# A change to a kernel

A Trainium2 kernel in Tile. Each change is traced through the code before it is run; then its result is given, and at the end why.

## The inputs

From the reference program:

~~~python
D_MODEL = 1024
BATCH = 1
SEQ = 128
DEPTH = 2
DEC_BATCH = 1
DEC_SEQ = 1024
PAST_LEN = 256
F32 = jnp.float32
GRID_W = 64
N_HEADS = 8
N_KV = 2
HEAD_DIM = 64
Q_GROUP = N_HEADS // N_KV
ATT_WIDTH = N_HEADS * HEAD_DIM
KV_WIDTH = N_KV * HEAD_DIM
ROPE_AXIS_DIM = HEAD_DIM // 2
ROPE_THETA = 10000.0
Q_BLOCK = 128
SC_WIDTH = D_MODEL - ATT_WIDTH
CONV_WIDTH = 3
C_HEADS = 8
C_DK = D_MODEL // C_HEADS
C_DV = D_MODEL // C_HEADS
C_WIDTH = C_HEADS * C_DK
CHUNK = 32
D_FF = 2816
N_ATTN_LAYERS = (DEPTH + 1) // 2
N_REC_LAYERS = DEPTH // 2
EVEN_IN_WIDTH = ATT_WIDTH + 2 * KV_WIDTH + 3 * SC_WIDTH
EVEN_SPLITS = (ATT_WIDTH, ATT_WIDTH + KV_WIDTH, ATT_WIDTH + 2 * KV_WIDTH,
               ATT_WIDTH + 2 * KV_WIDTH + SC_WIDTH, ATT_WIDTH + 2 * KV_WIDTH + 2 * SC_WIDTH)
ALPHA = (2 * DEPTH) ** 0.25
BETA = (8 * DEPTH) ** -0.25
EPS = 1e-6
kernel_name = 'hybrid_diffusion_prefix_trunk_step'
_drawn_inputs = setup_inputs
def setup_inputs(seed: int = 0) -> dict:
    key = jax.random.key(seed)
    ks = jax.random.split(key, 25)
    def nrm(idx, shape, scale):
        return jax.random.normal(ks[idx], shape, F32) * scale
    d_in = D_MODEL ** -0.5
    return {
        'x_prompt': nrm(0, (BATCH, SEQ, D_MODEL), 1.0),
        'x_sample': nrm(1, (DEC_BATCH, DEC_SEQ, D_MODEL), 1.0),
        'cache_k': nrm(2, (DEC_BATCH, N_ATTN_LAYERS, PAST_LEN, N_KV, HEAD_DIM), 1.0),
        'cache_v': nrm(3, (DEC_BATCH, N_ATTN_LAYERS, PAST_LEN, N_KV, HEAD_DIM), 1.0),
        'state_hgrn': nrm(4, (DEC_BATCH, N_REC_LAYERS, 2, C_HEADS, C_DK, C_DV), 0.5),
        'c': nrm(5, (DEC_BATCH, D_MODEL), 1.0),
        'c_ctx': nrm(6, (D_MODEL,), 1.0),
        'w_mod': nrm(7, (DEPTH, D_MODEL, 6 * D_MODEL), 0.5 * d_in),
        'b_mod': nrm(8, (DEPTH, 6 * D_MODEL), 0.02),
        'ln1_g': 1.0 + nrm(9, (DEPTH, D_MODEL), 0.02),
        'ln1_b': nrm(10, (DEPTH, D_MODEL), 0.02),
        'ln2_g': 1.0 + nrm(11, (DEPTH, D_MODEL), 0.02),
        'ln2_b': nrm(12, (DEPTH, D_MODEL), 0.02),
        'attn_w_in': nrm(13, (N_ATTN_LAYERS, D_MODEL, EVEN_IN_WIDTH), d_in),
        'attn_q_gain': 1.0 + nrm(14, (N_ATTN_LAYERS, HEAD_DIM), 0.02),
        'attn_k_gain': 1.0 + nrm(15, (N_ATTN_LAYERS, HEAD_DIM), 0.02),
        'sconv_w': nrm(16, (N_ATTN_LAYERS, CONV_WIDTH, SC_WIDTH), CONV_WIDTH ** -0.5),
        'attn_w_out': nrm(17, (N_ATTN_LAYERS, ATT_WIDTH + SC_WIDTH, D_MODEL), (ATT_WIDTH + SC_WIDTH) ** -0.5 * BETA),
        'hgrn_w_in': nrm(18, (N_REC_LAYERS, D_MODEL, 5 * C_WIDTH), d_in),
        'hgrn_lb_logits': nrm(19, (DEPTH, 2, C_WIDTH), 0.5),
        'hgrn_norm_g': 1.0 + nrm(20, (N_REC_LAYERS, C_DV), 0.02),
        'hgrn_w_out': nrm(21, (N_REC_LAYERS, C_WIDTH, D_MODEL), C_WIDTH ** -0.5 * BETA),
        'ffn_w_up': nrm(22, (DEPTH, D_MODEL, 2 * D_FF), d_in),
        'ffn_conv_w': nrm(23, (DEPTH, CONV_WIDTH, 2 * D_FF), CONV_WIDTH ** -0.5),
        'ffn_w_down': nrm(24, (DEPTH, D_FF, D_MODEL), D_FF ** -0.5 * BETA),
    }
def setup_inputs(seed=0):
    import zlib
    import numpy as np
    out = dict(_drawn_inputs(seed))
    spreads = {}
    factors = {'cache_k': 8.0,
     'cache_v': 8.0,
     'state_hgrn': 8.0,
     'attn_q_gain': 8.0,
     'attn_k_gain': 9.023,
     'hgrn_norm_g': 48.764}
    for name, (base, spread) in spreads.items():
        noise = np.random.default_rng([zlib.crc32(name.encode()), seed]).standard_normal(out[name].shape)
        drawn = base * np.exp(spread * noise) if base else spread * noise
        out[name] = jnp.asarray(drawn.astype(out[name].dtype))
    for name, factor in factors.items():
        out[name] = (out[name] * factor).astype(out[name].dtype)
    return out
~~~

## The kernel

This version passes the check below. Parts that the changes do not touch are left out, as marked.

~~~python
from contextlib import ExitStack
import numpy as np
import concourse.bass as bass
import concourse.tile as tile
from concourse import mybir
from concourse.masks import make_identity
F32 = mybir.dt.float32
F32R = mybir.dt.float32r
U8 = mybir.dt.uint8
I32 = mybir.dt.int32
AF = mybir.ActivationFunctionType
ALU = mybir.AluOpType
ET = mybir.EngineType
ALL = {ET.PE, ET.Activation, ET.Pool, ET.DVE, ET.SP}
AX = mybir.AxisListType
PSUM = bass.MemoryType.PSUM
P = 128
D = 1024
KT = 8
NT = 9
NTOK = 1152
FF = 2816
NF = 22
DEPTH = 2
ALPHA = float((2 * DEPTH) ** 0.25)
EPS = 1e-6
GRID_W = 64
HD = 64
PW = 1160
# ... lines 30 to 35 stand in the diff
    [(1, 768, 770, 384)],
]
FGROUPS = [[0, 1], [2, 3, 4, 5], [6, 7, 8, 9], [10, 11, 12, 13], [14, 15, 16, 17], [18, 19, 20, 21]]
def r32(ap):
    return ap.bitcast(F32)
def oidx(t):
    return 0 if t == 0 else 129 + 128 * (t - 1)
def hsegs(c, padded):
    return [(cond, h0 if padded else y0, n) for cond, y0, h0, n in GSEG[c]]
FILL = {"arrays": 2, "level": 4, "state": 2, "out": 4}
EARLY = 3
class Halves:
    def __init__(self, halves):
        self.halves = halves
    def ks(self, k, kk, c0, n):
        return self.halves[k // 4][:, k % 4:k % 4 + kk, c0:c0 + n]
    def k(self, k, c0, n):
        return self.halves[k // 4][:, k % 4, c0:c0 + n]
def build(tc, ins, outs, consts):
    nc = tc.nc
    ctx = ExitStack()
    mm = nc.tensor.matmul
    cst = ctx.enter_context(tc.tile_pool(name="cst", reuse_waits="tile", bufs=1))
    wp = ctx.enter_context(tc.tile_pool(name="wp", reuse_waits="tile", bufs=1))
    hp = ctx.enter_context(tc.tile_pool(name="hp", reuse_waits="tile", bufs=1))
    dp = ctx.enter_context(tc.tile_pool(name="dp", bufs=1, space=bass.MemoryType.DRAM))
    def mm3(ps, l, r, start, stop):
        mm(ps, l[0], r[0], start=start, stop=False)
        mm(ps, l[0], r[1], start=False, stop=False)
        mm(ps, l[1], r[0], start=False, stop=stop)
    def wraw(src, a, b, ring=None):
        pool, bufs = ring or (wp, 2)
        raw = pool.tile([P, 1024], F32, tag="wraw", bufs=bufs, name="wraw")
        nc.sync.dma_start(raw[:, :a * b].rearrange("p (a b) -> p a b", b=b), src)
        return raw, a, b
    def wsplit(raw, a, b, ring=None, eng=None):
        n = a * b
        pool, bufs = ring or (wp, 3)
        hi = pool.tile([P, 1024], F32R, tag="whi", bufs=bufs, name="whi")
        lo = pool.tile([P, 1024], F32R, tag="wlo", bufs=bufs, name="wlo")
        nc.scalar.activation(hi[:, :n], raw[:, :n], AF.Copy)
        (eng or nc.gpsimd).tensor_tensor(lo[:, :n], raw[:, :n], r32(hi[:, :n]), op=ALU.subtract)
        return (hi[:, :n].rearrange("p (a b) -> p a b", b=b),
                lo[:, :n].rearrange("p (a b) -> p a b", b=b))
    def wload(src, a, b, ring=None, eng=None):
        return wsplit(*wraw(src, a, b), ring, eng)
    def wcols(w, c0, n=P):
        return w[:, c0:c0 + n].rearrange("(k p) f -> p k f", p=P)
# ... lines 84 to 95 left out
    fcw = cst.tile([P, 264], F32, name="fcw")
    sil = cst.tile([P, 2, KT], F32, name="sil")
    mods = cst.tile([P, 2, 2, 48], F32, name="mods")
    s1 = cst.tile([P, 2, KT], F32, name="s1")
    hgb = cst.tile([P, 2, 2, 2, 2, KT], F32, name="hgb")
    lbc = cst.tile([P, 2, 16], F32, name="lbc")
    gd = [[dp.tile([2, D], F32, name=f"gd{l}{a}") for a in range(2)] for l in range(2)]
    def mod_col(l, cond, j, k):
        return mods[:, l, cond, j * KT + k:j * KT + k + 1]
    def mod_chunk(l, f0, psp, tag):
# ... lines 106 to 109 left out
        pending.append(finish)
    def mod_pieces(l, f0, psp, tag):
        wm = ins["w_mod"][l].rearrange("(k p) f -> p k f", p=P)
        raws = {}
        def load(a):
            raws[a] = accp.tile([P, 1024], F32, tag="mraw", bufs=2, name="mraw")
            nc.sync.dma_start(raws[a].rearrange("p (a b) -> p a b", b=512), wm[:, 2 * a:2 * a + 2, f0:f0 + 512])
        def compute(a):
            if a == 0:
                raws["acc"] = accp.tile([P, 2, 512], F32, tag="macc", bufs=mbufs, name="macc")
            acc, raw = raws["acc"], raws.pop(a)
# ... lines 121 to 128 left out
        def finish():
            c0 = f0 // P
# ... lines 131 to 140 left out
    def mod_finish(keep=0):
        while len(pending) > keep:
            pending.pop(0)()
    def gate_store(l, j):
        for cond in range(2):
            nc.sync.dma_start(gd[l][j // 3][cond].rearrange("(k p) -> p k", p=P), mods[:, l, cond, j * KT:(j + 1) * KT])
# ... lines 147 to 149 left out
    def new_h(padded=True):
        hT = tuple(Halves([hp.tile([P, 4, PW], F32R, tag=f"h{q}{a}", name=f"h{q}{a}") for a in range(2)])
# ... lines 152 to 167 left out
    def ln_stats(z, small, two=False):
        st = small.tile([P, 2, 6], F32, tag="bst", bufs=3, name="bst")
        mv = small.tile([P, 4], F32, tag="bmv", bufs=3, name="bmv")
        for hf in range(2):
# ... lines 172 to 183 left out
        nc.vector.scalar_tensor_tensor(z, p2, 1.0, z if other is None else other, op0=ALU.mult, op1=ALU.add,
                                       accum_out=mv[:, 0:1])
        nc.vector.tensor_scalar(mv[:, 1:2], mv[:, 0:1], -1.0 / D, None, op0=ALU.mult)
        nc.scalar.activation(p2 if junk is None else junk, z, AF.Square, bias=mv[:, 1:2], accum_out=mv[:, 2:3])
# ... lines 188 to 193 left out
    def affine_rows(pool, l, i):
        gb = pool.tile([P, 2, D], F32, tag="gb", name="gb")
        for a, name in enumerate(("ln2_g", "ln2_b") if i else ("ln1_g", "ln1_b")):
            nc.sync.dma_start(gb[:, a, :], ins[name][l].partition_broadcast(P))
        return gb
# ... lines 199 to 201 left out
    def ln_affine(xn, gb, out, dst, eng=None):
# ... lines 203 to 206 left out
    def ln_out(c, xns, l, i, bank, tmp, hT, segs, ks=range(0, KT, 2)):
        for k0 in ks:
            t2 = tmp()[:, :768].rearrange("p (a b) -> p a b", b=384)
# ... lines 210 to 224 left out
            for cond, h0, n in segs:
                hi = hT[0].ks(k0, 2, h0, n)
                lo = hT[1].ks(k0, 2, h0, n)
# ... lines 228 to 231 left out
    pu = qk.enter_context(tc.tile_pool(name="puA", reuse_waits="tile", bufs=1, space=PSUM))
    w_in = ins["attn_w_in"][0]
    hT = new_h()
    def bank(name):
        return pd.tile([P, 512], F32, tag="d", name=name)
    with ExitStack() as st:
        pd = st.enter_context(tc.tile_pool(name="pdS", reuse_waits="tile", bufs=5, space=PSUM))
        sp = st.enter_context(tc.tile_pool(name="sp", reuse_waits="tile", bufs=1))
# ... lines 240 to 249 left out
        ps = bank("psA")
# ... lines 251 to 259 left out
        def load_x(q):
            cols = slice(q * 256, (q + 1) * 256)
            xq.append(sp.tile([P, NT, 256], F32, tag="xq", bufs=3, name="xq"))
# ... lines 263 to 266 left out
        def modulation(b):
            parts = []
            for a in range(2):
                raw = sp.tile([P, 4, 2, P], F32, tag="mr", bufs=6, name="mr")
                for j in range(2):
                    nc.sync.dma_start(raw[:, :, j, :], wm[:, 4 * a:4 * a + 4, j, b * P:(b + 1) * P])
                hi = sp.tile([P, 4, 256], F32R, tag="mhi", bufs=4, name="mhi")
# ... lines 274 to 295 left out
            ht = sp.tile([P, NTOK], F32, tag="ht", bufs=2, name="ht")
# ... lines 297 to 327 left out
        ps = bank("psB")
        nc.tensor.transpose(ps[:, 0:P], rB, ident)
        nc.vector.tensor_copy(colB, ps[:, 0:P])
        ps = bank("psC")
# ... lines 332 to 349 left out
    av = ap.enter_context(tc.tile_pool(name="av", reuse_waits="tile", bufs=1))
# ... lines 351 to 358 left out
        ps = pu.tile([P, 3, 512], F32, tag="u", name="psu")
# ... lines 360 to 365 left out
    with ExitStack() as st:
        wk = st.enter_context(tc.tile_pool(name="wk", reuse_waits="tile", bufs=1))
        st.enter_context(qk)
        pus = [st.enter_context(tc.tile_pool(name="puA2", reuse_waits="tile", bufs=1, space=PSUM)), pu]
        pd = st.enter_context(tc.tile_pool(name="pdA", reuse_waits="tile", bufs=2, space=PSUM))
        def work(shape, tag, bufs=2):
# ... lines 372 to 381 left out
        for a, src in enumerate(("cache_k", "cache_v")):
# ... lines 383 to 472 left out
    sp_ = ap.enter_context(tc.tile_pool(name="scp", reuse_waits="tile", bufs=1))
    sc32 = sp_.tile([P, 4, SW], F32, name="sc32")
    with ExitStack() as st:
        wk = st.enter_context(tc.tile_pool(name="wkc", reuse_waits="tile", bufs=1))
        accp, mbufs = wk, 2
        pu = st.enter_context(tc.tile_pool(name="puC0", reuse_waits="tile", bufs=2, space=PSUM))
        pd = st.enter_context(tc.tile_pool(name="pdC0", reuse_waits="tile", bufs=2, space=PSUM))
# ... lines 480 to 487 left out
            pr = wk.tile([P, 3, IW], F32, tag="pr", bufs=1, name="pr")
# ... lines 489 to 503 left out
    with ExitStack() as st:
        at = st.enter_context(tc.tile_pool(name="at", reuse_waits="tile", bufs=1))
        pB = st.enter_context(tc.tile_pool(name="pB", reuse_waits="tile", bufs=8, space=PSUM))
        def bank(name):
            return pB.tile([P, 512], F32, tag="b", name=name)
# ... lines 509 to 515 left out
        steps = pieces
# ... lines 517 to 522 left out
            qs = wp.tile([P, 1024], F32, tag="wraw", bufs=2, name="qs").rearrange(
                "p (h a d) -> p h a d", a=2, d=HD)
# ... lines 525 to 607 left out
            PT = wp.tile([P, 1024], F32R, tag=("wlo", "whi")[turn["kt"] % 2], bufs=3, name="PT").rearrange(
                "p (a b) -> p a b", b=512)
            PTs[i] = PT
            if i % 5 == 5 - 1:
                p32 = wp.tile([P, 1024], F32, tag="wraw", bufs=2, name="p32")[:, :512]
# ... lines 613 to 693 left out
        for a, b in ((768, SW), (384, 768), (0, 384)):
            for j in range(4):
                hi = rhsb[0][:, j, a:b]
# ... lines 697 to 701 left out
    xd = [dp.tile([NTOK, D], F32, name=f"xd{n}") for n in range(2)]
    sd = [dp.tile([NF, P, SW], F32, name=f"sd{n}") for n in range(2)]
    xh = [dp.tile([NTOK, D], F32, name=f"xh{n}") for n in range(2)]
    ogd = dp.tile([8, P, NTOK], F32, name="ogd")
    ypool = {}
    def open_y(n):
        ypool["st"] = ExitStack()
        ypool["p"] = ypool["st"].enter_context(tc.tile_pool(name=f"yp{n}", reuse_waits="tile", bufs=1, side="right"))
    def new_y():
        return [ypool["p"].tile([P, D], F32, tag=f"y{t}", name=f"y{t}") for t in range(NT)]
    def cond_of(t):
        return 0 if t == 0 else 1
    def rows_of(x, t):
        return x[t * P:(t + 1) * P, :]
    def out_projection():
        wk = prj.enter_context(tc.tile_pool(name="wk3", reuse_waits="tile", bufs=1))
        pt_ = prj.enter_context(tc.tile_pool(name="ptB", reuse_waits="tile", bufs=2, space=PSUM))
        pd = prj.enter_context(tc.tile_pool(name="pdB", reuse_waits="tile", bufs=3, space=PSUM))
        ln_scales(0, 0)
        hT = rhsA
        w_out = ins["attn_w_out"][0]
        def w_unit(n):
            hf, kk = n // 4, n % 4
# ... lines 725 to 736 left out
        def tmp():
            return wk.tile([P, 768], F32, tag="ht", bufs=2, name="ht")
# ... lines 739 to 743 left out
        todo, pss = [], {}
        def products(t, hf):
            o = oidx(t)
            if hf == 0:
                pss[t] = pd.tile([P, 2, 512], F32, tag="d", name="psd")
            for k in range(KT):
                w = units[4 * hf + k // 2]
                mm3(pss[t][:, hf, :], (rhsA[0].k(k, o, P), rhsA[1].k(k, o, P)),
                    (w[0][:, k % 2, :], w[1][:, k % 2, :]), k == 0, k == KT - 1)
# ... lines 753 to 777 left out
    wpre = []
    def up_cols(l, n):
        return wcols(ins["ffn_w_up"][l], (n // 2 if n % 2 else NF + n // 2) * P), KT, P
    def ffn_raws(l):
        wpre.extend(wraw(*up_cols(l, n)) for n in range(2))
    def ffn_splits(l, n, eng=None):
        for _ in range(n):
            wpre.append(wsplit(*wpre.pop(0), eng=eng))
    def down_unit(l, u):
        w_dn = ins["ffn_w_down"][l].rearrange("(f p) d -> p f d", p=P)
        f0, hf = (0, u) if u < 2 else (2 + 4 * ((u - 2) // 4) + 2 * (u % 2), (u - 2) // 2 % 2)
        return w_dn[:, f0:f0 + 2, hf * 512:(hf + 1) * 512], 2, 512
    def ffn_up(l, hT, mod_list, xdst, steps, y, dw):
        with ExitStack() as st:
            fp = st.enter_context(tc.tile_pool(name=f"fp{l}", reuse_waits="tile", bufs=1))
            nonlocal accp, mbufs
            accp, mbufs = fp, 2
            pd = st.enter_context(tc.tile_pool(name=f"pdF{l}", reuse_waits="tile", bufs=2, space=PSUM))
            pu = st.enter_context(tc.tile_pool(name=f"puF{l}", reuse_waits="tile", bufs=2, space=PSUM))
            N = 2 * NF
            ws = {0: wpre.pop(0), 1: wpre.pop(0)}
            raws = {2: wraw(*up_cols(l, 2))}
            pss, cvs, pieces = {}, {}, []
            def bank():
                return pd.tile([P, 512], F32, tag="d", name="psl")
            def tmp():
                return fp.tile([P, 768], F32, tag="ht", bufs=2, name="ht")
            def products(n, order):
                if n not in pss:
                    pss[n] = pu.tile([P, 3, 512], F32, tag="u", name="psu")
                w, ps = ws[n], pss[n]
                for c, k in order:
                    a = c * OW
                    mm3(ps[:, c, :IW], (w[0][:, k, :], w[1][:, k, :]),
                        (hT[0].k(k, a, IW), hT[1].k(k, a, IW)), k == 0, k == KT - 1)
            def conv(n):
                ps, f = pss.pop(n), n // 2 if n % 2 else NF + n // 2
                t = fp.tile([P, SW], F32, tag="cv", bufs=4, name="cv")
                t3 = t.rearrange("p (a b) -> p a b", b=OW)
                cw = [fcw[:, l * 132 + q * 44 + f:l * 132 + q * 44 + f + 1] for q in range(3)]
                if n == N - 1:
                    last = fp.tile([P, 3, IW], F32, tag="last", name="last")
                    nc.scalar.activation(last, ps[:, :, :IW], AF.Copy)
                    ps = last
                nc.scalar.activation(t3, ps[:, :, 1:1 + OW], AF.Copy, scale=cw[1])
                nc.vector.scalar_tensor_tensor(t3, ps[:, :, 0:OW], cw[0], t3, op0=ALU.mult, op1=ALU.add)
                nc.vector.scalar_tensor_tensor(t3, ps[:, :, 2:2 + OW], cw[2], t3, op0=ALU.mult, op1=ALU.add)
                if n % 2 == 0:
                    nc.scalar.activation(t, t, AF.Silu)
                else:
                    nc.vector.tensor_tensor(t, t, cvs[n - 1], op=ALU.mult)
                cvs[n] = t
            def order(c):
                return [(c, k) for k in range(KT)]
            def store(n):
                if n > 0 and n % 2:
                    nc.sync.dma_start(sd[l][n // 2], cvs.pop(n))
                    cvs.pop(n - 1)
            def prepare(n):
                if n + 3 < N:
                    raws[n + 3] = wraw(*up_cols(l, n + 3))
                elif n + 3 - N < 2:
                    raws[n + 3] = wraw(*down_unit(l, n + 3 - N))
                if n + 2 < N:
                    ws[n + 2] = wsplit(*raws.pop(n + 2))
            def mods_ahead():
                for a in range(2):
                    if not pieces and mod_list:
                        fs = mod_pieces(*mod_list.pop(0), pd, "d")
                        pieces.extend([(fs, b) for b in range(4)])
                    if pieces:
                        fs, b = pieces.pop(0)
                        fs[0](b)
                        ready.append((fs, b))
            ready, ends = [], []
            gb = affine_rows(fp, l, 0)
            for n in range(N):
                while ends and ends[0][0] <= n - 2:
                    ends.pop(0)[1]()
                if n == 0:
                    for c in (2, 1, 0):
                        todo = steps.get(c - 1, [])
                        for x in range(2):
                            for kh in range(2):
                                products(x, order(c)[4 * kh:4 * kh + 4])
                                if todo:
                                    todo.pop(0)(bank, tmp)
                    nc.scalar.activation(gb, gb, AF.Copy, scale=ALPHA)
                elif n > 1:
                    products(n, order(2) + order(1) + order(0) if n < N - 1 else
                             [(c, 4 * kh + k) for kh in range(2) for c in (2, 1, 0) for k in range(4)])
                ws.pop(n)
                store(n - 2)
                if n == N - 1:
                    for u in range(2):
                        dws[u] = wsplit(*raws.pop(N + u))
                if n:
                    conv(n - 1)
                prepare(n)
                for fs, b in ready:
                    fs[1](b)
                    if b == 3:
                        ends.append((n, fs[2]))
                ready.clear()
                if 2 <= n <= 18 and n % 2 == 0:
                    t = NT - n // 2
                    residual(y[t], gb, (nc.gpsimd, nc.gpsimd))
                if 4 <= n <= 20 and n % 2 == 0:
                    t = NT + 1 - n // 2
                    nc.sync.dma_start(rows_of(xdst, t), y[t])
                if n >= 1:
                    mods_ahead()
                if n == 32:
                    gate_store(l, 5)
                if n == N - 4:
                    for a in range(2):
                        sraws.append(sraw(l, a, dw))
                if n == N - 1:
                    for f in range(2):
                        split_s(l, f, dw)
                if l == 0 and n == 20:
                    gate_store(1, 2)
            conv(N - 1)
            store(N - 1)
# ... lines 902 to 910 stand in the diff
        gi = next(i for i, grp in enumerate(FGROUPS) if f in grp)
        n, a = f - FGROUPS[gi][0], gi % 2
# ... lines 913 to 922 stand in the diff
            lp = st.enter_context(tc.tile_pool(name=f"lp{l}", reuse_waits="tile", bufs=1))
            pl = st.enter_context(tc.tile_pool(name=f"plF{l}", reuse_waits="tile", bufs=2, space=PSUM))
            su = st.enter_context(ExitStack())
            pd = su.enter_context(tc.tile_pool(name=f"pdD{l}", reuse_waits="tile", bufs=6, space=PSUM))
            y = new_y()
            NU = NF
            us, raws = dws, {}
            def split_unit(u):
                us[u] = wsplit(*raws.pop(u), (lp, 3) if u in (5, 6, 7, 8, 12, 13, 14, 18, 19, 20) else None)
            def raw_unit(u):
                if u < NU:
                    raws[u] = wraw(*down_unit(l, u))
            def lbank():
                return pl.tile([P, 512], F32, tag="l", name="psl")
            def x1_tile():
                return lp.tile([P, D], F32, tag="xx", bufs=2, name="x1")
            rows = lp.tile([P, 2, D], F32, name="rows")
            def products(ps, gi, t, units):
                o = oidx(t)
                s, m = parts[gi], len(FGROUPS[gi])
                for n in range(m):
                    w = us[units[n // 2]]
                    mm3(ps, (s[0].k(n, o, P), s[1].k(n, o, P)), (w[0][:, n % 2, :], w[1][:, n % 2, :]),
                        n == 0, n == m - 1)
            later, xxs, gb = [], {}, None
            def x1_pair(n):
                if n < 18:
                    xx = x1_tile()
# ... lines 951 to 960 stand in the diff
                    units = [hf] if gi == 0 else [4 * gi - 2 + 2 * hf, 4 * gi - 1 + 2 * hf]
                    nxt = [2, 3] if units == [1] else [] if gi == 0 else [units[0] + 2, units[0] + 3]
                    last = gi == len(FGROUPS) - 2
                    if last and hf:
                        nxt += [units[0] + 4]
                    for t in range(NT - 1, -1, -1):
                        ps = pd.tile([P, 512], F32, tag="d", name="psd")
                        products(ps, gi, t, units)
                        if gi == 0:
                            nc.scalar.activation(y[t][:, cols], ps, AF.Copy)
                        else:
                            nc.vector.tensor_tensor(y[t][:, cols], y[t][:, cols], ps, op=ALU.add)
                        if t in (8, 6, 3) and nxt:
                            u = nxt.pop(0)
                            split_unit(u)
                            raw_unit(u + 2)
                        if t in (7, 5, 4, 2) and nf < FGROUPS[gi + 1][-1] + 1 and (t > 3 or gi == 0):
                            if gi == 0 or nf < FGROUPS[gi + 1][0] + 2 * (hf + 1):
                                split_s(l, nf, dw)
                                nf += 1
                        if gi == 1 and t == 1 and hf == 0:
# ... lines 982 to 988 stand in the diff
                            n = 9 * hf + NT - 1 - t
                            if n % 2 == 0:
                                x1_pair(n + 2)
                            nc.gpsimd.tensor_tensor(yy, yy, rows[:, cond_of(t), cols], op=ALU.mult)
                            later.append((yy, xxs.pop(n)))
                            if len(later) > 2:
                                a, b = later.pop(0)
                                nc.vector.tensor_tensor(a, a, b, op=ALU.add)
            for a, b in later:
                nc.vector.tensor_tensor(a, a, b, op=ALU.add)
            su.close()
            pw = st.enter_context(tc.tile_pool(name=f"pwF{l}", reuse_waits="tile", bufs=3, space=PSUM))
            gi = len(FGROUPS) - 1
            todo, behind, end = [], [], None
            def settle(t):
# ... lines 1004 to 1008 left out
                behind = tail(t, y, gb, x1_tile, lbank, lp, todo)
            for t in range(NT - 1, -1, -1):
                ps = pw.tile([P, 2, 512], F32, tag="w", name="psw")
                products(ps[:, 0, :], gi, t, [NU - 4, NU - 3])
                if t == NT - 1:
# ... lines 1014 to 1016 left out
                if todo:
                    todo.pop(0)()
                products(ps[:, 1, :], gi, t, [NU - 2, NU - 1])
                if todo:
                    todo.pop(0)()
                p2 = ps.rearrange("p a b -> p (a b)")
                nc.vector.tensor_tensor(p2, p2, rows[:, cond_of(t), :], op=ALU.mult)
                end = ln_sums(y[t], p2, lp)
# ... lines 1025 to 1031 left out
    def tail0(t, y, gb, x1_tile, bank, lp, todo):
        if t == NT - 1:
            ln_scales(0, 1)
            state["h"] = tuple(Halves([hp.tile([P, 4, PW], F32R, tag=f"h{q}0", name=f"h{q}0"),
                                       parts[len(FGROUPS) - 1][q].halves[0]]) for q in range(2))
        if t % 3 == 0:
            c = t // 3
            fs = [lambda bank, tmp, k0=k0: ln_out(c, y[3 * c:3 * c + 3], 0, 1, bank, tmp, state["h"], hsegs(c, False),
                                                  (k0,)) for k0 in range(0, KT, 2)]
            def tmp():
                return lp.tile([P, 768], F32, tag="ht", bufs=2, name="ht")
            n = (0, 3, 4)[c]
            later0.extend(fs[n:])
            now = [lambda f=f: f(bank, tmp) for f in fs[:n]]
            if c:
                todo.append(lambda: None)
            now[2:2] = [lambda: None] * (c == 2)
            todo += now
        return []
    state = {}
    region = ExitStack()
    region.enter_context(tc.manual_schedule(engines=ALL))
    open_y(0)
    y = new_y()
    prj = ExitStack()
    steps = {0: out_projection()}
    prj.close()
    dwx = ExitStack()
    dw = dwx.enter_context(tc.tile_pool(name="dw", reuse_waits="tile", bufs=1))
    ffn_up(0, rhsA, mod_todo + [(1, f0) for f0 in range(512, 6144, 512)], xd[0], steps, y, dw)
    w_in = ins["hgrn_w_in"][0]
    def first_raw(n):
        w0.append(wraw(wcols(w_in, (0, 1024, 3072)[n]), KT, P))
# ... lines 1065 to 1071 left out
    hT = state["h"]
    gpx, gsx, psx = ExitStack(), ExitStack(), ExitStack()
    gp = gpx.enter_context(tc.tile_pool(name="gp", reuse_waits="tile", bufs=1))
    gs = gsx.enter_context(tc.tile_pool(name="gs", reuse_waits="tile", bufs=1))
    pm = psx.enter_context(tc.tile_pool(name="pmG", reuse_waits="tile", bufs=2, space=PSUM))
    pp = psx.enter_context(tc.tile_pool(name="ppG", reuse_waits="tile", bufs=2, space=PSUM))
    psc = psx.enter_context(tc.tile_pool(name="pscG", reuse_waits="tile", bufs=4, space=PSUM))
# ... lines 1079 to 1090 left out
        ps = pp.tile([P, 512], F32, tag="p", name="psp")
# ... lines 1092 to 1111 left out
    def t3(ap):
        return ap.rearrange("p (a b) -> p a b", b=P)
    class Head:
# ... lines 1115 to 1186 left out
        def level(self, lv, c):
# ... lines 1188 to 1192 left out
            for q3 in range(3):
                c0 = c * 384 + q3 * P
# ... lines 1195 to 1197 left out
            for half, arrs in ((0, slice(0, 2)), (1, slice(2, 4))):
                x = X[:, arrs, cols].rearrange("p a (n s r) -> p a n s r", s=2, r=hh)[:, :, :, half, :]
                eng = nc.vector if half else nc.gpsimd
# ... lines 1201 to 1274 left out
        hi, lo = (q.ks(a, n, c * 384, 384) for q in hT)
        nc.scalar.activation(hi, r32(lo), AF.Copy)
        eng.tensor_tensor(lo, r32(lo), r32(hi), op=ALU.subtract)
# ... lines 1278 to 1303 left out
    wts, raws = {}, {}
    def raw_of(n):
        raws[n] = wraw(wcols(w_in, seq[n][0]), KT, P) if n < NS else out_raw(n - NS)
    def split_of(n):
        wts[n] = wsplit(*raws.pop(n), eng=nc.vector)
# ... lines 1309 to 1326 left out
    def early():
        for t in range(NT - 1, -1, -1):
            pss = [pp.tile([P, 512], F32, tag="p", name="pse") for _ in range(2)]
# ... lines 1330 to 1338 left out
    todo = projections()
# ... lines 1340 to 1342 left out
        for _ in range(n):
# ... lines 1344 to 1355 left out
    def tmp():
        ring["h"] += 1
        return hts[ring["h"] % 2]
# ... lines 1359 to 1381 left out
    rp = rsx.enter_context(tc.tile_pool(name="rp", reuse_waits="tile", bufs=1, side="right"))
    gb = affine_rows(rp, 0, 1)
    nc.scalar.activation(gb, gb, AF.Copy, scale=ALPHA)
    rest = list(range(NT - 1, -1, -1))
    def residual_steps(n):
        ts = [rest.pop(0) for _ in range(min(n, len(rest)))]
# ... lines 1388 to 1401 left out
        for _ in chunk_steps(wf[0], hd.ev_f(1) if n == 0 else evf, c):
# ... lines 1403 to 1415 left out
    for h in range(8):
# ... lines 1417 to 1420 left out
        steps = end_of(pq(h + 1)) - 6 * FILL["state"] if nh else end_of(pg(7))
# ... lines 1422 to 1430 left out
        if h == 7:
# ... lines 1432 to 1436 left out
            wq = wqx.enter_context(tc.tile_pool(name="wq", reuse_waits="tile", bufs=1, side="right"))
# ... lines 1438 to 1489 left out
        next(res, None)
# ... lines 1491 to 1496 left out
        for _ in res:
            pass
    gpx.close()
    prj = ExitStack()
    wk = prj.enter_context(tc.tile_pool(name="wkH", reuse_waits="tile", bufs=1))
    units = {}
    def out_unit(h, raw):
        units[h] = flat(wsplit(*raw, (wk, 4) if h < 7 else None, nc.vector if h % 2 else None))
# ... lines 1505 to 1510 left out
    for _ in todo:
        pass
    psx.close()
    def recurrence_out():
        pt_ = prj.enter_context(tc.tile_pool(name="ptH", reuse_waits="tile", bufs=2, space=PSUM))
        pd = prj.enter_context(tc.tile_pool(name="pdH", reuse_waits="tile", bufs=3, space=PSUM))
        def pbank():
            return pt_.tile([P, 512], F32, tag="t", name="psl")
        def tmp():
            return wk.tile([P, 768], F32, tag="ht", bufs=2, name="ht")
        def normalized(c):
            return [lambda bank, tmp, k0=k0: ln_out(c, y[3 * c:3 * c + 3], 1, 0, bank, tmp, hT, hsegs(c, True), (k0,))
                    for k0 in range(0, KT, 2)]
        todo, end, xs = [], None, []
        def load_x(t):
            xx = wk.tile([P, D], F32, tag="wraw", bufs=3, name="xx")
            nc.sync.dma_start(xx, rows_of(xh[1], t))
            xs.append(xx)
        load_x(8)
        for t in range(NT - 1, -1, -1):
# ... lines 1531 to 1534 left out
            ps = pd.tile([P, 2, 512], F32, tag="d", name="psd")
            for hf in range(2):
                cols = slice(hf * 512, (hf + 1) * 512)
                for h in range(EARLY, 8):
                    w = units[h]
                    mm3(ps[:, hf, :], (hT[0].k(h, t * P, P), hT[1].k(h, t * P, P)), (w[0][:, cols], w[1][:, cols]),
                        h == EARLY, h == 7)
                if hf == 0 and end:
                    end()
                    if t % 3 == 2:
                        todo += normalized((t + 1) // 3)
                elif todo:
                    todo.pop(0)(pbank, tmp)
                if hf and todo and t < 2:
                    todo.pop(0)(pbank, tmp)
            p2, xx = ps.rearrange("p a b -> p (a b)"), xs.pop(0)
            nc.vector.tensor_tensor(p2, p2, y[t], op=ALU.add)
            nc.vector.tensor_tensor(p2, p2, rows[:, cond_of(t), :], op=ALU.mult)
            end = ln_sums(y[t], p2, wk, xx, xx)
            if t < 2:
                ffn_splits(1, 1, nc.vector)
            for q in hT:
                for half in q.halves:
                    if t in (8, 0):
                        zero_pads(half, PADS[2:] if t else PADS[:2])
        end()
        return todo + normalized(0)
    steps = {0: recurrence_out()}
    prj.close()
    wqx.close()
    def tail1(t, y, gb, x1_tile, bank, lp, todo):
        dst = outs[0][0] if t == 0 else outs[1][0, (t - 1) * P:t * P, :]
# ... lines 1567 to 1575 stand in the diff
    region.close()
    ctx.close()
def _tables():
    n = 1024
    row = np.repeat(np.arange(n // GRID_W, dtype=np.float32), GRID_W)
    col = np.tile(np.arange(GRID_W, dtype=np.float32), n // GRID_W)
    inv = np.power(np.float32(10000.0), -np.arange(0, 32, 2, dtype=np.float32) / np.float32(32)).astype(np.float32)
    ang = np.concatenate([row[:, None] * inv, col[:, None] * inv], axis=-1).astype(np.float32)
    c, s = np.cos(ang), np.sin(ang)
    ct = np.concatenate([c[:, :16], c[:, :16], c[:, 16:], c[:, 16:]], axis=-1)
    stb = np.concatenate([-s[:, :16], s[:, :16], -s[:, 16:], s[:, 16:]], axis=-1)
    def lay(a):
        a = np.concatenate([a, a], axis=-1).reshape(8, 128, 128).transpose(1, 0, 2)
        return np.ascontiguousarray(a.astype(np.float32))
    i = np.arange(128)
# ... lines 1591 to 1598 left out
def kernel(**inputs):
# ... lines 1600 to 1611 left out
    for i, (shape, dtype) in enumerate(_OUTS):
        dt = mybir.dt.from_np(np.dtype(dtype))
        outs.append(nc.dram_tensor(f"out_{i}_dram", shape, dt, kind="ExternalOutput").ap())
# ... lines 1615 to 1617 left out
    return tuple(r.results[0][f"out_{i}_dram"] for i in range(len(_OUTS)))
~~~

## The check

Each version is built for the chip and then run in the instruction-level simulator with its race detector on. The run must end, and the outputs must be finite and agree with the reference within bounds. A version can fail by a data race, a semaphore race, a deadlock, NaN or inf, wrong values, a read of memory that it has not written, or a refusal by the build. The simulator fills memory that was never written with NaN and refuses most reads of bytes that still belong to an earlier tile. Tile gives a tile its slot at its first write; tiles of one tag take their slots in the order in which the code first writes them, while other ready work may be reordered; a deadlock over slots is found when the kernel is built.

## Change 1, to the kernel above

~~~diff
--- before.py
+++ after.py
@@ -30,6 +30,8 @@
 IW = 388
 OW = 386
 SW = 3 * OW
+HW = 580
+HO = HW - 2
 GSEG = [
     [(0, 0, 1, 128), (1, 128, 130, 256)],
     [(1, 384, 386, 384)],
@@ -902,9 +904,232 @@
             for _, f in ends:
                 f()
     sraws = []
+    def ffn_up_fast(l, hT, steps, y):
+        N0 = 6
+        fs = ExitStack()
+        fp = fs.enter_context(tc.tile_pool(name=f"fq{l}", reuse_waits="tile", bufs=1))
+        first, fgs = ExitStack(), ExitStack()
+        fg = fgs.enter_context(tc.tile_pool(name=f"fg{l}", reuse_waits="tile", bufs=1))
+        pd = first.enter_context(tc.tile_pool(name=f"pdF{l}", reuse_waits="tile", bufs=2, space=PSUM))
+        pu = first.enter_context(tc.tile_pool(name=f"puF{l}", reuse_waits="tile", bufs=2, space=PSUM))
+        ws = {0: wpre.pop(0), 1: wpre.pop(0)}
+        raws = {2: wraw(*up_cols(l, 2))}
+        pss, cvs = {}, {}
+        def bank():
+            return pd.tile([P, 512], F32, tag="d", name="psl")
+        def tmp():
+            return fg.tile([P, 768], F32, tag="ht", bufs=2, name="ht")
+        def taps(f):
+            return [fcw[:, l * 132 + q * 44 + f:l * 132 + q * 44 + f + 1] for q in range(3)]
+        def products(n, order):
+            if n not in pss:
+                pss[n] = pu.tile([P, 3, 512], F32, tag="u", name="psu")
+            w, ps = ws[n], pss[n]
+            for c, k in order:
+                a = c * OW
+                mm3(ps[:, c, :IW], (w[0][:, k, :], w[1][:, k, :]),
+                    (hT[0].k(k, a, IW), hT[1].k(k, a, IW)), k == 0, k == KT - 1)
+        def conv(n):
+            ps = pss.pop(n)
+            t = fp.tile([P, 1160], F32, tag="t", bufs=3, name="cv")[:, :SW]
+            t3 = t.rearrange("p (a b) -> p a b", b=OW)
+            cw = taps(n // 2 if n % 2 else NF + n // 2)
+            nc.scalar.activation(t3, ps[:, :, 1:1 + OW], AF.Copy, scale=cw[1])
+            nc.vector.scalar_tensor_tensor(t3, ps[:, :, 0:OW], cw[0], t3, op0=ALU.mult, op1=ALU.add)
+            nc.vector.scalar_tensor_tensor(t3, ps[:, :, 2:2 + OW], cw[2], t3, op0=ALU.mult, op1=ALU.add)
+            if n % 2 == 0:
+                nc.scalar.activation(t, t, AF.Silu)
+            else:
+                nc.vector.tensor_tensor(t, t, cvs.pop(n - 1), op=ALU.mult)
+            cvs[n] = t
+        tp, ts, held = None, {}, None
+        def put(n, j, x, eng):
+            hi, lo = (ts[n][q][:, j, :] for q in range(2))
+            nc.scalar.activation(hi, x, AF.Copy)
+            eng.tensor_tensor(lo, x, r32(hi), op=ALU.subtract)
+        def sums(j):
+            b = []
+            for a, c0 in ((0, 0), (0, HW - 2), (1, 0), (1, HW - 2)):
+                x = fp.tile([P, HW], F32, tag="S", bufs=4, name="b")
+                nc.vector.tensor_tensor(x, *(r32(hT[q].k(4 * a + j, c0, HW)) for q in range(2)), op=ALU.add)
+                b.append(x)
+            b11, b12, b21, b22 = b
+            nc.vector.tensor_tensor(b11, b12, b11, op=ALU.subtract)
+            put(1, j, b11, nc.gpsimd)
+            nc.vector.tensor_tensor(held[:, j, :], b22, b12, op=ALU.subtract)
+            nc.vector.tensor_tensor(b22, b22, b11, op=ALU.subtract)
+            put(2, j, b22, nc.gpsimd)
+            nc.vector.tensor_tensor(b21, b21, b22, op=ALU.subtract)
+            put(4, j, b21, nc.gpsimd)
+        for n in range(N0):
+            if n == 0:
+                for c in (2, 1, 0):
+                    todo = steps.get(c - 1, [])
+                    for x in range(2):
+                        for kh in range(2):
+                            products(x, [(c, 4 * kh + k) for k in range(4)])
+                            if todo:
+                                todo.pop(0)(bank, tmp)
+            elif n > 1:
+                products(n, [(c, k) for c in (2, 1, 0) for k in range(KT)])
+            ws.pop(n)
+            if n > 2 and n % 2:
+                nc.sync.dma_start(sd[l][n // 2 - 1], cvs.pop(n - 2))
+            if n:
+                conv(n - 1)
+            if n + 3 < N0 + 2:
+                raws[n + 3] = wraw(*up_cols(l, n + 3))
+            if n + 2 < N0:
+                ws[n + 2] = wsplit(*raws.pop(n + 2))
+            if n == 0:
+                for t in range(NT - 1, -1, -1):
+                    nc.sync.dma_start(rows_of(xd[l], t), y[t])
+                ypool["st"].close()
+            if n == 1:
+                fgs.close()
+                tps = ExitStack()
+                tp = tps.enter_context(tc.tile_pool(name=f"tp{l}", reuse_waits="tile", bufs=1, side="right"))
+                for m in (1, 2, 4):
+                    ts[m] = [tp.tile([P, 4, HW], F32R, tag=f"T{m}{q}", name=f"T{m}{q}") for q in range(2)]
+                ts[3] = [hT[q].halves[0][:, :, HW:2 * HW] for q in range(2)]
+                held = tp.tile([P, 4, HW], F32, tag="u", bufs=2, name="held")
+            if 1 <= n <= 4:
+                sums(n - 1)
+        conv(N0 - 1)
+        first.close()
+        for j in range(4):
+            put(3, j, held[:, j, :], nc.vector)
+        pq = fs.enter_context(tc.tile_pool(name=f"pq{l}", reuse_waits="tile", bufs=4, space=PSUM))
+        P0, NP = N0 // 2, NF
+        NO = 7 * (NP - P0)
+        wts, S, pr = {}, {}, {P0: (raws.pop(N0 + 1)[0], raws.pop(N0)[0])}
+        def pair_raws(p):
+            if p < NP:
+                pr[p] = tuple(wraw(*up_cols(l, 2 * p + 1 - x))[0] for x in range(2))
+        def weight_sums(p, part):
+            a, b = pr[p]
+            a11, a12, a21, a22 = a[:, :512], a[:, 512:], b[:, :512], b[:, 512:]
+            if part == 0:
+                S[p] = [fp.tile([P, HW], F32, tag="S", bufs=4, name="S")[:, :512] for _ in range(4)]
+                nc.vector.tensor_tensor(S[p][0], a21, a22, op=ALU.add)
+                nc.vector.tensor_tensor(S[p][1], S[p][0], a11, op=ALU.subtract)
+            else:
+                nc.vector.tensor_tensor(S[p][2], a11, a21, op=ALU.subtract)
+                nc.vector.tensor_tensor(S[p][3], a12, S[p][1], op=ALU.subtract)
+        def operand(o):
+            if o >= NO:
+                return
+            p, q = P0 + o // 7, o % 7
+            if q == 1:
+                weight_sums(p, 0)
+            if q == 2:
+                weight_sums(p, 1)
+            a, b = pr[p]
+            src = (a[:, :512], None, None, None, a[:, 512:], b[:, 512:], None)[q]
+            if src is None:
+                src = S[p][{1: 1, 2: 2, 3: 0, 6: 3}[q]]
+            if o % 2 == 0:
+                wts[o // 2] = [wp.tile([P, 1024], F32R, tag=tag, bufs=3, name=tag) for tag in ("whi", "wlo")]
+            hi, lo = (w[:, 512 * (o % 2):512 * (o % 2) + 512] for w in wts[o // 2])
+            nc.scalar.activation(hi, src, AF.Copy)
+            nc.gpsimd.tensor_tensor(lo, src, r32(hi), op=ALU.subtract)
+            if q == 5:
+                pair_raws(p + 1)
+        def moving(q, k, c0):
+            if q in (0, 4, 6):
+                return [hT[x].k(k + (4 if q else 0), (HW - 2 if q == 6 else 0) + c0, HW // 2) for x in range(2)]
+            m = {1: 2, 2: 3, 3: 1, 5: 4}[q]
+            return [ts[m][x][:, k, c0:c0 + HW // 2] for x in range(2)]
+        def product(o, ps):
+            q = o % 7
+            w = [x[:, 512 * (o % 2):512 * (o % 2) + 512].rearrange("p (k f) -> p k f", f=P) for x in wts[o // 2]]
+            for a in range(2):
+                for k in range(4):
+                    mm3(ps[:, a, :HW // 2], (w[0][:, k, :], w[1][:, k, :]), moving(q, k, a * (HW // 2)),
+                        k == 0, k == 3)
+        def two(ap):
+            return ap.rearrange("p (a b) -> p a b", b=HW // 2)
+        def conv_first(p, x, u):
+            t = fp.tile([P, 1160], F32, tag="t", bufs=3, name="t")[:, :2 * HO].rearrange("p (a b) -> p a b", b=HO)
+            nc.scalar.activation(t, u[:, :, 1:1 + HO], AF.Copy, scale=taps(p + NF * x)[1])
+            return t
+        def conv_rest(p, x, u, t):
+            for c0 in (0, 2):
+                nc.vector.scalar_tensor_tensor(t, u[:, :, c0:c0 + HO], taps(p + NF * x)[c0], t, op0=ALU.mult,
+                                               op1=ALU.add)
+        def keep(p, t):
+            nc.sync.dma_start(sd[l][p][:, :2 * HO].rearrange("p (a b) -> p a b", b=HO), t)
+        for o in range(4):
+            operand(o)
+        nc.sync.dma_start(sd[l][P0 - 1], cvs.pop(N0 - 1))
+        old = None
+        for p in range(P0, NP):
+            last = p == NP - 1
+            u = tp.tile([P, 4, HW], F32, tag="u", bufs=2, name="u")
+            us = [u[:, 2 * x:2 * x + 2, :] for x in range(2)]
+            e1 = fp.tile([P, HW], F32, tag="e1", name="e1")
+            for q in range(7):
+                o = 7 * (p - P0) + q
+                operand(o + 4)
+                if last and q == 3:
+                    for x in range(2):
+                        raws[x] = wraw(*down_unit(l, x))
+                    for f in range(2):
+                        raw = tp.tile([P, 4, HW], F32, tag=f"T1{f}", name="sraw").rearrange(
+                            "p a b -> p (a b)")[:, :2 * HO]
+                        nc.sync.dma_start(raw, sd[l][f][:, :2 * HO])
+                        sraws.append(raw)
+                if last and q == 4:
+                    dws[0] = wsplit(*raws.pop(0))
+                if last and q == 6:
+                    split_s(l, 0, None)
+                    split_s(l, 1, None)
+                ps = pq.tile([P, 2, 512], F32, tag="q", name="psq")
+                if old and q == 0:
+                    old["t2"] = conv_first(p - 1, 1, old["us"][1])
+                    conv_rest(p - 1, 1, old["us"][1], old["t2"])
+                    old["t1"] = conv_first(p - 1, 0, old["us"][0])
+                if old and q == 1:
+                    nc.scalar.activation(old["t2"], old["t2"], AF.Silu)
+                    conv_rest(p - 1, 0, old["us"][0], old["t1"])
+                if old and q == 2:
+                    nc.vector.tensor_tensor(old["t1"], old["t1"], old["t2"], op=ALU.mult)
+                if old and q == 3:
+                    keep(p - 1, old["t1"])
+                product(o, ps)
+                add = nc.vector.tensor_tensor
+                b, e = ps[:, :, :HW // 2], two(e1)
+                c11, c12, c21, c22 = (two(u[:, x, :]) for x in range(4))
+                if q == 0:
+                    nc.scalar.activation(e, b, AF.Copy)
+                elif q == 1:
+                    add(c12, e, b, op=ALU.add)
+                elif q == 2:
+                    add(c21, c12, b, op=ALU.add)
+                elif q == 3:
+                    add(c22, c21, b, op=ALU.add)
+                    add(c12, c12, b, op=ALU.add)
+                elif q == 4:
+                    add(c11, e, b, op=ALU.add)
+                elif q == 5:
+                    add(c21, c21, b, op=ALU.add)
+                elif q == 6:
+                    add(c12, c12, b, op=ALU.add)
+            old = {"us": us}
+        dws[1] = wsplit(*raws.pop(1))
+        t2 = conv_first(NP - 1, 1, us[1])
+        conv_rest(NP - 1, 1, us[1], t2)
+        t1 = conv_first(NP - 1, 0, us[0])
+        nc.scalar.activation(t2, t2, AF.Silu)
+        conv_rest(NP - 1, 0, us[0], t1)
+        nc.vector.tensor_tensor(t1, t1, t2, op=ALU.mult)
+        keep(NP - 1, t1)
+        tps.close()
+        fs.close()
+        open_y(2)
     def sraw(l, f, pool):
-        raw = pool.tile([P, SW], F32, tag="sraw", bufs=2, name="sraw")
-        nc.sync.dma_start(raw, sd[l][f])
+        raw = pool.tile([P, 2 * HO], F32, tag="sraw", bufs=2, name="sraw")
+        nc.sync.dma_start(raw, sd[l][f][:, :2 * HO])
         return raw
     dws, parts = {}, {}
     def split_s(l, f, dw):
@@ -913,10 +1138,10 @@
         if n == 0:
             parts[gi] = [Halves([hp.tile([P, 4, PW], F32R, tag=f"h{q}{a}", name=f"s{q}{a}")]) for q in range(2)]
         raw = sraws.pop(0)
-        hi, lo = (p.k(n, 0, SW) for p in parts[gi])
+        hi, lo = (p.k(n, 0, 2 * HO) for p in parts[gi])
         nc.scalar.activation(hi, raw, AF.Copy)
         nc.vector.tensor_tensor(lo, raw, r32(hi), op=ALU.subtract)
-        if f + 2 < NF:
+        if dw and f + 2 < NF:
             sraws.append(sraw(l, f + 2, dw))
     def ffn_down(l, xsrc, dw, tail, pre):
         with ExitStack() as st:
@@ -951,10 +1176,29 @@
                     for a in range(2):
                         hf, t = (n + a) // 9, NT - 1 - (n + a) % 9
                         xxs[n + a] = xx[:, a * 512:(a + 1) * 512]
-                        nc.sync.dma_start(xxs[n + a], rows_of(xsrc, t)[:, hf * 512:(hf + 1) * 512])
-            nf, nu = 2, 2
+                        nc.sync.dma_start(xxs[n + a], rows_of(xsum, t)[:, hf * 512:(hf + 1) * 512])
+            nf = 2
             raw_unit(2)
             raw_unit(3)
+            while len(sraws) < 2:
+                sraws.append(sraw(l, 2 + len(sraws), dw))
+            stream, xsum = [], xsrc
+            if l:
+                gb = affine_rows(lp, l, 0)
+                nc.scalar.activation(gb, gb, AF.Copy, scale=ALPHA)
+                xsum = xh[1]
+                def residual_of(t, gb):
+                    x = x1_tile()
+                    nc.sync.dma_start(x, rows_of(xsrc, t))
+                    yield
+                    yield
+                    for a, op in enumerate((ALU.mult, ALU.add)):
+                        nc.gpsimd.tensor_tensor(x, x, gb[:, a, :], op=op)
+                        yield
+                    yield
+                    nc.sync.dma_start(rows_of(xsum, t), x)
+                    yield
+                stream = [s for t in range(NT) for s in (residual_of(t, gb),) * 6]
             for gi, grp in enumerate(FGROUPS[:-1]):
                 for hf in range(2):
                     cols = slice(hf * 512, (hf + 1) * 512)
@@ -982,7 +1226,9 @@
                             gate_load(l, 5, rows)
                         if gi == len(FGROUPS) - 3 and t == 1 and hf:
                             x1_pair(0)
-                        if gi == 1 and t == 1 and hf and l:
+                        if gi and stream:
+                            next(stream.pop(0))
+                        if last and l and t == 8 and hf == 0:
                             gb = affine_rows(lp, l, 1)
                         if last:
                             yy = y[t][:, cols]
@@ -1567,9 +1813,9 @@
         v, g = nc.vector, nc.gpsimd
         eng = [(slice(0, 512), (v, v)), (slice(512, D), (v, g))] if t == 0 else [(slice(0, D), (v, g))]
         return [lambda: ln_affine(y[t], gb, x1_tile(), dst, eng)]
+    ffn_up_fast(1, hT, steps, y)
     dwx = ExitStack()
     dw = dwx.enter_context(tc.tile_pool(name="dw1", reuse_waits="tile", bufs=1))
-    ffn_up(1, hT, [], xd[1], steps, y, dw)
     ffn_down(1, xd[1], dw, tail1, {})
     ypool["st"].close()
     dwx.close()
~~~

### Trace

1. The diff, hunk by hunk.
 - Constants: HW = 580, HO = 578.
 - `ffn_up_fast`: pools `fq`, `fg`, `tp` (right side), PSUM `pdF1`/`puF1` (2 + 6 banks), then `pq` (4 tiles of 2 banks). Six units run the old way, then pairs 3..21 with seven half-depth products each. It stores raw `y` to `xd[1]`.
 - `sraw`/`split_s`: width 1156 in place of 1158, and `dw` may be None.
 - `ffn_down`: `x1_pair` reads `xsum`. With l = 1, `stream` builds the residual from `xd[1]` into `xh[1]` with tag `xx` (bufs 2). `gb` is loaded again in the last group.
 - End: `ffn_up_fast` replaces `ffn_up(1, ...)`, ahead of pool `dw1`.

2. Do the columns line up? Half 0 starts at column 0, half 1 at 578. Each gives 578 convolved columns, so pair output i has centre i + 1, as in the old layout of 386-wide blocks. The reader's greatest end is `oidx(8)` + 128 = 1025 + 128 = 1153, below 1156. The highest moving read of half 1 by the half-depth products is 578 + 290 + 290 = 1158, within PW = 1160. This closes.

3. Is the algebra right? The four sums are S0 = a21+a22, S1 = S0−a11, S2 = a11−a21, S3 = a12−S1. On the moving side, T1 = b12−b11, T2 = b22−T1, T3 = b22−b12, T4 = b21−T2. Products q = 0..6 are a11·b11, S1·T2, S2·T3, S0·T1, a12·b21, a22·T4, S3·b22. The adds give c11 = P0+P4, c12 = P0+P1+P3+P6, c21 = P0+P1+P2+P5, c22 = P0+P1+P2+P3. Expanding gives the 2×2 block product. `up_cols(l, 2p+1-x)` gives column block p for x = 0 and 22 + p for x = 1, matching `taps(p + NF * x)` and the Silu on x = 1. Correct.

4. Does `ts[3]` destroy an operand? It is columns 580..1159 of half 0. Afterwards the old contents of half 0 are read only by q = 0 at columns 0..579, while b21 and b22 are in half 1. The sums for j = 0..3 run at n = 1..4, and `put(3, ...)` follows the last `products`. No live bytes are lost.

5. Weight rings. Raw 6 is loaded at n = 3 and raw 7 at n = 4, and `pr[3]` takes (7, 6). `pair_raws(p+1)` comes at operand q = 5, after a and b are last read, because q = 6 reads S3. The whi/wlo tags have 3 slots. At the lead of four operands, 3 pairs at most are alive, the oldest being read by earlier matmuls. NO = 7·19 = 133, so the last pair index is 66. At o = 130 the split for `dws[0]` takes the slot of pair 64, which held o = 128 and 129, both issued. This also closes.

6. The last pair puts `sraw` into tags `T10`/`T11` at q = 3, before `product(o, ps)` of that same q reads `ts[1]`. Is that a cycle? The DMA on SP must await the q = 3 matmuls. Those matmuls need only weights prepared at the operand call four products earlier, T1, and a PSUM slot freed by vector adds. None of these waits on the two SP loads, nor on the `keep(p - 1, ...)` behind them. The load is late but no circle shows. How the builder treats a slot whose last reader is written later remains a small risk.

7. `split_s(l, 0, None)` at q = 6 takes tags `h00` and `h10`, which are half 0. Product 6 reads half 1 at 578, and product 2 was the last reader of T3. Closed.

8. Space and banks. PSUM is 2 + 6 = 8 banks, then 4·2 = 8. SBUF in bytes: hp 4·18560 = 74240, wp 8·4096 = 32768, fq 13920 + 9280 + 2320 = 25520, tp 6·9280 + 2·9280 = 74240, total 206768. The printed `cst` tiles add fcw 1056, sil 64, mods 768, s1 64, hgb 512, lbc 128 = 2592, making 209360. The Trainium skill's SBUF page gives about 208 KiB usable, leaving about 3,400 for unprinted constants. The unprinted lines decide, and nothing shown overruns.

9. New operands: GpSimd gets only SBUF tiles in `put`, `operand` and `residual_of`. The PSUM operands go to VectorE with one PSUM input each, or to ScalarE. Legal.

10. Who writes `xh[1]` before `x1_pair` reads it? `residual_of` has six yields: load, idle, multiply, add, idle, store. `stream` repeats each generator six times for `t in range(NT)`, so 54 entries run in order t = 0, 1, ..., 8. Entries 0..5 are tile 0, entries 42..47 tile 7, entries 48..53 tile 8, with the store of tile 8 at entry 53.

11. Consumption: `if gi and stream: next(stream.pop(0))` takes one entry per (hf, t). Group 1 takes 0..17, group 2 takes 18..35, group 3 takes 36..53. In group 3, hf = 1, t = 1 is iteration 9 + 7 = 16, entry 52. The store of tile 8 comes at t = 0, entry 53.

12. The first reader: `if gi == len(FGROUPS) - 3 and t == 1 and hf: x1_pair(0)` with `len(FGROUPS)` = 6 fires at that same iteration 16, ahead of entry 52. In `x1_pair(0)`, a = 0 gives hf = 0, t = 8, and a = 1 gives t = 7. Tile 7 was stored at entry 47. Tile 8 has its add done in SBUF at entry 51, but its store is written after this load.

13. Would dependency tracking mend it? Tracking follows written order, so the load precedes the later store as write-after-read and takes what `xh[1]` held. `load_x` in `recurrence_out` reads `rows_of(xh[1], t)`, so those rows already hold the previous block's residual: finite and written, but another quantity. Slots do not block: tile 8's residual has one `xx` slot and `x1_pair(0)` the other.

14. Consequence: in the last group, t = 8, hf = 0, `later.append((yy, xxs.pop(n)))` with n = 0 adds the stale half row block to `y[8][:, :512]`. The layer norm of those 128 rows then runs over wrong sums, and tile 8 goes to `outs[1]` rows 896..1023. The other tiles are read after their stores.

15. Weighing: the mistimed read of tile 8 follows from written order on every schedule, raises no race or NaN, and changes 128 output rows grossly. The slot order of step 6 and the space of step 8 are only possible earlier faults. The forecast is a finished run with finite but wrong values.

Verdict before the run: it gives wrong values (chance of passing: 5 in 100).

### Result

The version produced NaN or inf.

~~~text
NonfiniteError: gd11_86 has 131072 nan elements, 100%
~~~

## Trying a fix

The message names `gd11_86`, the DRAM tile `gd[1][1]`. Its 131072 NaN elements are 128 x 1024, likely one gate row broadcast to all partitions by `gate_load(l, 5, rows)`, whose body is left out. The tile holds only 2 x 1024 elements, and 100% NaN means never written. Its writer is `gate_store(l, 5)`, as 5 // 3 = 1; it sits in `ffn_up` at `n == 32`. The change replaced `ffn_up(1, ...)` by `ffn_up_fast`, which has no such call. A repair must store gate 5 of layer 1 before `ffn_down` loads it; `ffn_up_fast` replaces the old writer, and `mods` is finished by then. The same slip, a read ahead of its write, is step 12: `x1_pair(0)` reads tile 8 of `xh[1]` before entry 53 stores it. Building tile 8 first cures that.

~~~diff
--- before.py
+++ after.py
@@ -986,4 +986,5 @@
                     nc.sync.dma_start(rows_of(xd[l], t), y[t])
                 ypool["st"].close()
+                gate_store(l, 5)
             if n == 1:
                 fgs.close()
@@ -1199,5 +1200,5 @@
                     nc.sync.dma_start(rows_of(xsum, t), x)
                     yield
-                stream = [s for t in range(NT) for s in (residual_of(t, gb),) * 6]
+                stream = [s for t in range(NT - 1, -1, -1) for s in (residual_of(t, gb),) * 6]
             for gi, grp in enumerate(FGROUPS[:-1]):
                 for hf in range(2):
~~~

Both rows of `gd[1][1]` are now written before the gate is loaded. With the stream reversed, tile 8 is stored at entry 5 and tile 7 at entry 11, ahead of `x1_pair(0)`; tile 0 is stored at entry 53, before the last group asks for it. No space is added and the `xx` slots rotate as before. What remains is a race or value fault behind the NaN, or in left-out lines, such as rounding from the half-depth sums. Chance of passing: 83 in 100.

The patched version passed the check.

The run confirms the first hunk: gate 5 of layer 1 is stored and the NaN is gone, with nothing of the change given up; the patched version was not run on a chip. The reversed stream was not tested alone, so that hunk rests on the code. The store could also stand later in `ffn_up_fast`, at any point before `ffn_down`. The try took the body of `gate_load`, which is left out, as likely.

## Why change 1 failed

The rule is the check's own: memory that was never written holds NaN, and a DRAM read has to come after the line that fills it. Before the change, the call `ffn_up(1, hT, [], xd[1], steps, y, dw)` made that write.

A chip would be harmed too (not run): if `gate_load`, whose body is left out, copies `gd[1][1]` into `rows` as its call suggests, `rows` would hold whatever the DRAM held and would scale every down-projection row.

The second fault goes by written order: a load written ahead of a store to the same rows takes the earlier contents. Before the change, `x1_pair` read `xsrc`, which `ffn_up` had filled.

The trace in hindsight. Step 1 is true in what it lists but incomplete. It recorded "`ffn_up_fast` replaces `ffn_up(1, ...)`", and no step went through the rest of what the dropped call did. It was assumed that the new function covers all its effects. Reading the body of `ffn_up` with l = 1, line by line, against `ffn_up_fast` would have shown the gap. Step 15's "raises no race or NaN" holds for the `xh[1]` fault alone, not for the version. Its claim that steps 6 and 8 hold the only possible earlier faults was false, since the gate load in group 1 comes ahead of `x1_pair(0)` in group 3. So its forecast of finite values was false too.

Steps 10 to 14 stand on recount, but that fault comes later than the gate load, and no run shows it alone. The patched version runs the stream from tile 8 down.

Step 6's worry about a cycle came to nothing: the patched version keeps those loads where they were, and it builds and passes.

To carry over. When a new function takes the place of a call, list every store and side effect of the old body for that call's arguments, and find for each remaining DRAM read the line that still writes it.
